# A change to a kernel

A Trainium2 kernel in raw Bass. Each change is traced through the code before it is run; then its result is given, and at the end why.

## The inputs

From the reference program:

~~~python
D_MODEL = 1024
BATCH = 1
SEQ = 512
DEPTH = 2
DEC_BATCH = 8
DEC_SEQ = 4
PAST_LEN = 2048
PAGE_SIZE = 128
N_HEADS = 8
N_KV_HEADS = 2
HEAD_DIM = D_MODEL // N_HEADS
KV_GROUP = N_HEADS // N_KV_HEADS
ROT_DIM = HEAD_DIM // 4
IDX_HEADS = 8
IDX_DIM = 64
IDX_ROT = IDX_DIM // 4
TOPK_MAX = 256
CONV_CH = D_MODEL
CONV_W = 3
D_FF = 4 * D_MODEL
N_META = 16
ROPE_THETA = 500000.0
QBLK = 128
LN_EPS = 1e-5
ALPHA = (2 * DEPTH) ** 0.25
BETA = (8 * DEPTH) ** -0.25
Q_W = N_HEADS * HEAD_DIM
KV_W = N_KV_HEADS * HEAD_DIM
IQ_W = IDX_HEADS * IDX_DIM
SPLITS = (Q_W, KV_W, KV_W, IQ_W, IDX_DIM, IDX_HEADS, CONV_CH, CONV_CH, CONV_CH, D_MODEL, D_MODEL)
P_TOTAL = Q_W + 2 * KV_W + IQ_W + IDX_DIM + IDX_HEADS + 3 * CONV_CH + 2 * D_MODEL
kernel_name = 'dsa_shortconv_gated_hybrid_step'
_drawn_inputs = setup_inputs
def setup_inputs(seed: int = 0) -> dict:
    key = jax.random.key(seed)
    ks = jax.random.split(key, 24)
    n_pages = PAST_LEN // PAGE_SIZE
    n_pool = (DEC_BATCH * n_pages * 5) // 4
    f32 = jnp.float32
    nrm = lambda k, s: jax.random.normal(k, s, f32)
    perm = jax.random.permutation(ks[0], n_pool)[:DEC_BATCH * n_pages]
    return {
        'x_prompt': nrm(ks[1], (BATCH, SEQ, D_MODEL)),
        'x_sample': nrm(ks[2], (DEC_BATCH, DEC_SEQ, D_MODEL)),
        'cache_k': nrm(ks[3], (DEPTH, n_pool, PAGE_SIZE, N_KV_HEADS, HEAD_DIM)),
        'cache_v': nrm(ks[4], (DEPTH, n_pool, PAGE_SIZE, N_KV_HEADS, HEAD_DIM)),
        'cache_idx_k': nrm(ks[5], (DEPTH, n_pool, PAGE_SIZE, IDX_DIM)),
        'state_conv': nrm(ks[6], (DEPTH, DEC_BATCH, CONV_W - 1, CONV_CH)),
        'page_table': perm.reshape(DEC_BATCH, n_pages).astype(jnp.int32),
        'meta_tokens': nrm(ks[7], (N_META, D_MODEL)),
        'w_in': nrm(ks[8], (DEPTH, D_MODEL, P_TOTAL)) * D_MODEL ** -0.5,
        'conv_w': nrm(ks[9], (DEPTH, CONV_W, CONV_CH)) * CONV_W ** -0.5,
        'w_attn_out': nrm(ks[10], (DEPTH, Q_W, D_MODEL)) * Q_W ** -0.5,
        'w_conv_out': nrm(ks[11], (DEPTH, CONV_CH, D_MODEL)) * CONV_CH ** -0.5,
        'w_o': nrm(ks[12], (DEPTH, D_MODEL, D_MODEL)) * (D_MODEL ** -0.5 * BETA),
        'ln1_g': 1.0 + 0.02 * nrm(ks[13], (DEPTH, D_MODEL)),
        'ln1_b': 0.02 * nrm(ks[14], (DEPTH, D_MODEL)),
        'w_up': nrm(ks[15], (DEPTH, D_MODEL, D_FF)) * D_MODEL ** -0.5,
        'w_down': nrm(ks[16], (DEPTH, D_FF, D_MODEL)) * (D_FF ** -0.5 * BETA),
        'ln2_g': 1.0 + 0.02 * nrm(ks[17], (DEPTH, D_MODEL)),
        'ln2_b': 0.02 * nrm(ks[18], (DEPTH, D_MODEL)),
    }
def setup_inputs(seed=0):
    import zlib
    import numpy as np
    out = dict(_drawn_inputs(seed))
    spreads = {}
    factors = {}
    for name, (base, spread) in spreads.items():
        noise = np.random.default_rng([zlib.crc32(name.encode()), seed]).standard_normal(out[name].shape)
        drawn = base * np.exp(spread * noise) if base else spread * noise
        out[name] = __import__('jax').numpy.asarray(drawn.astype(out[name].dtype))
    for name, factor in factors.items():
        out[name] = (out[name] * factor).astype(out[name].dtype)
    return out
~~~

## The kernel

This version passes the check below. Parts that the changes do not touch are left out, as marked.

~~~python
from contextlib import ExitStack, contextmanager
import concourse.bass as bass
from concourse import mybir
F32 = mybir.dt.float32
F32R = mybir.dt.float32r
BF16 = mybir.dt.bfloat16
I32 = mybir.dt.int32
U32 = mybir.dt.uint32
ACT = mybir.ActivationFunctionType
ALU = mybir.AluOpType
AX_X = mybir.AxisListType.X
P = 128
DM = 1024
KC = DM // P
DEPTH = 2
SEQ, N_META = 512, 16
RP = SEQ + N_META
NB, NS = 8, 4
RS = NB * NS
R = RP + RS
RH = R // 2
HEADS, KVH, HD = 8, 2, 128
# ... lines 23 to 27 left out
PAST, PAGE = 2048, 128
NPG = PAST // PAGE
TPP = PAST // P
KEYS_S = PAST + RS
# ... lines 32 to 34 left out
NG = DFF // DM
P_TOTAL = 7240
COL_Q, COL_K, COL_V, COL_QI, COL_KI = 0, 1024, 1280, 1536, 2048
# ... lines 38 to 48 left out
PTILES = TILES[:5]
# ... lines 50 to 56 left out
ORDER = (4, 0, 1, 2, 3)
# ... lines 58 to 67 left out
def apart(eng, started):
    eng.sem_inc(started, 1)
class Chain:
    def __init__(self, eng, sem, started):
        self.eng, self.sem, self.started, self.base, self.k = eng, sem, started, 0, 0
# ... lines 73 to 93 left out
def trunk_program(nc, a):
    with ExitStack() as ctx:
        def sb(name, shape, dt):
            return ctx.enter_context(nc.sbuf_tensor(name, shape, dt))
# ... lines 98 to 101 left out
        def at(name, shape, dt, off):
            return nc.alloc_sbuf_tensor_at(name, shape, dt, offset=off)
        BIG = KC * R * 4
        X = sb("X", [P, KC, R], F32)
        off_axh, off_axl, off_ahh, off_ahl = (arena(n, BIG) for n in ("r_axh", "r_axl", "r_ahh", "r_ahl"))
        AXh, AXl = at("AXh", [P, KC, R], F32R, off_axh), at("AXl", [P, KC, R], F32R, off_axl)
# ... lines 108 to 113 stand in the diff
        Q = at("Q", [P, KC, R], F32, off_q)
        SD = at("SD", [P, R], F32, off_q)
        RSTD = at("RSTD", [P, R], F32, off_q + 4 * R)
        XS, SS = at("XS", [P, R], F32, off_q + 8 * R), at("SS", [P, R], F32, off_q + 12 * R)
        off_sg = arena("r_sg", BIG)
        SG = at("SG", [P, KC, R], F32, off_sg)
# ... lines 120 to 138 left out
        KI, KD = at("KI", [P, R], F32, off_u + 8960), at("KD", [P, R], F32, off_u + 11200)
# ... lines 140 to 142 left out
        PP = [at(f"PP{i}", [P, RP], F32, off_u + 6688 + 2112 * i) for i in range(2)]
        PPT = [at(f"PPT{i}", [P, w], F32, off_u + 10912 + 2048 * i) for i, w in enumerate((512, 384))]
        MS = at("MS", [RS, KEYS_S], BF16, off_u)
# ... lines 146 to 148 left out
        NAT = [at(f"NAT{i}", [P, DM], F32, off_u + 4096 * i) for i in range(2)]
# ... lines 150 to 162 left out
        TKS = at("TKS", [RS, KEYS_S], F32, o)
        PS_S = at("PS_S", [P, KEYS_S], F32, off_m)
        O_S = at("O_S", [P, KV_W], F32, off_m + 8320)
        VT = at("VT", [P, KVH, R], F32, off_m)
        PALL = at("PALL", [P, P], F32, off_m + 1024)
        SCN = at("SCN", [P, P], F32, off_m + 2 * 4 * R)
        QIh = [at(f"QIh{c}", [P, RP], F32R, off_m + (8 * R + 4 * P + 4 * RP * c if c < 3 else 0)) for c in range(4)]
        SELF = at("SELF", [RS, 2, P], F32, off_m)
        SQ = at("SQ", [P, KC, RH], F32, off_m)
# ... lines 172 to 174 left out
        ident = sb("ident", [P, P], F32)
        identb = sb("identb", [P, P], BF16)
        caus = sb("caus", [P, P], F32)
        causb = sb("causb", [P, P], BF16)
        ones = sb("ones", [P, P], F32)
        selb = sb("selb", [RS, 2, P], BF16)
        expand = sb("expand", [P, P], F32)
        pick = sb("pick", [P, 2, RS], F32)
        newok = sb("newok", [RS, RS], F32)
# ... lines 184 to 187 left out
        WIB = sb("WIB", [P, 2, RS], F32)
# ... lines 189 to 192 left out
        top = sb("top", [P, 4, 8], F32)
        st = sb("st", [P, 16], F32)
        stp = sb("stp", [P, 2, 4], F32)
        eps, one = sb("eps", [P, 1], F32), sb("one", [P, 1], F32)
        PS = [ctx.enter_context(nc.psum_tensor(f"PS{s}", [P, 2, 512], F32)) for s in range(2)]
# ... lines 198 to 203 stand in the diff
        hi_done = [sem(f"hi_done{s}") for s in range(2)]
        lo_done = [sem(f"lo_done{s}") for s in range(2)]
        mm_done = [sem(f"mm_done{s}") for s in range(6)]
        half_mm, half_ea, half_ed, v1_ev = sem("half_mm"), sem("half_ea"), sem("half_ed"), sem("v1_ev")
        hid_ready = sem("hid_ready")
        evac_done = [sem(f"evac_done{s}") for s in range(2)]
# ... lines 210 to 217 stand in the diff
        qi_split = sem("qi_split")
        ki_t, ki_e, wi_mm, wib_ready = sem("ki_t"), sem("ki_e"), sem("wi_mm"), sem("wib_ready")
        kv_t, kv_e = sem("kv_t"), sem("kv_e")
        out_small = sem("out_small")
        out_k, out_v = [sem(f"out_k{i}") for i in range(2)], sem("out_v")
# ... lines 223 to 244 left out
        w_in_v = a["w_in"].rearrange("l (c p) n -> l p c n", p=P)
# ... lines 246 to 251 left out
        def rope_swap(half):
            return [(j + half) % (2 * half) if j < 2 * half else j for j in range(32)]
        @block.sync
        def _(sp):
            def load(s, n, src):
                sp.wait_ge(lo_done[s], n + 1)
# ... lines 258 to 269 stand in the diff
                for j, n in enumerate(("ln1_g", "ln1_b", "ln2_g", "ln2_b")):
                    sp.dma_start(PALL[56 * l + 8 * j:56 * l + 8 * j + 8, :],
# ... lines 272 to 285 stand in the diff
                load(0, use(0, 1), wcol(w_in_v, l, COL_QI + 2 * P))
                load(1, use(1, 1), wcol(w_in_v, l, COL_QI + 3 * P))
                load(0, use(0, 2), wcol(w_in_v, l, COL_KI))
                load(1, use(1, 2), wcol(w_in_v, l, COL_K))
                load(0, use(0, 3), wcol(w_in_v, l, COL_K + P))
                load(1, use(1, 3), wcol(w_in_v, l, COL_V))
                load(0, use(0, 4), wcol(w_in_v, l, COL_V + P))
                with sp.Fori(0, 4) as i:
                    for s in range(2):
                        load(s, l * USES[s] + (phase_use(s, QH) + i), wcol(w_in_v, l, COL_Q + s * P + i * (2 * P)))
                with sp.Fori(0, 4) as i:
                    for s in range(2):
                        load(s, l * USES[s] + (phase_use(s, GA) + i), wcol(w_in_v, l, COL_GA + s * P + i * (2 * P)))
                with sp.Fori(0, KC) as c:
                    for k, col in enumerate((COL_H, COL_CG, COL_BG, COL_GB)):
                        s, n = gate_use(k, c)
                        load(s, l * USES[s] + n, wcol(w_in_v, l, c * P + col))
                for name, ph in (("w_conv_out", CONV), ("w_attn_out", AO), ("w_o", WO)):
                    with sp.Fori(0, 4) as i:
                        for s in range(2):
                            load(s, l * USES[s] + (phase_use(s, ph) + i), wcol(w_views[name], l, s * P + i * (2 * P)))
                with sp.Fori(0, NG) as g:
                    with sp.Fori(0, 4) as i:
                        for s in range(2):
                            load(s, l * USES[s] + g * 8 + i + phase_use(s, MLP),
                                 wcol(w_views["w_up"], l, g * DM + i * (2 * P) + s * P))
                    with sp.Fori(0, 4) as i:
                        for s in range(2):
                            load(s, l * USES[s] + g * 8 + i + phase_use(s, MLP + 1),
                                 wcol(w_down_v, l * NG + g, i * (2 * P) + s * P))
                if l + 1 < DEPTH:
                    for s in range(2):
                        load(s, use(s, USES[s]), wcol(w_in_v, l + 1, COL_QI + P * s))
        @block.gpsimd
        def _(pool):
            def rest(s, n, slot):
                pool.wait_ge(hi_done[s], n + 1)
                pool.tensor_tensor(WL[slot][:, :, :], ST[s][:, :, :], WH[slot][:, :, :].bitcast(F32),
                                   ALU.subtract).then_inc(lo_done[s], 1)
# ... lines 325 to 330 left out
            for l in range(DEPTH):
                if l == 0:
                    pool.wait_ge(setup_t, 6)
# ... lines 334 to 343 left out
                pool.wait_ge(a_ready, l * READY + 16)
# ... lines 345 to 358 left out
                def gather(g, h, rows):
                    for b4 in range(4):
                        b = 4 * g + b4
                        pool.indirect_dma_start(KVB[h][b4][:].rearrange("p t d -> p (t d)"), None, rows,
# ... lines 363 to 390 left out
                def column_rests(ph, slots):
                    for t, slot in enumerate(slots):
# ... lines 393 to 400 left out
        def _(pe):
# ... lines 402 to 408 left out
            def unit(s, u, e, hi, lo, ready=None, slot=None, out=None, after=a_ready):
                slot, out = s if slot is None else slot, PS[s] if out is None else out
# ... lines 411 to 413 left out
                for k in range(KC):
                    if ready is not None:
                        pe.wait_ge(after, ready + k)
                    for x, y in ((WH[slot], hi), (WL[slot], hi), (WH[slot], lo)):
                        for h in range(2):
                            mm = pe.matmul(out[:, h, 0:RH], x[:, k, :], y[:, k, RH * h:RH * h + RH],
# ... lines 420 to 422 left out
            def half_unit(i, s, u, slot, ev, hi, lo, ready=None):
# ... lines 424 to 428 left out
                for k in range(KC):
                    if ready is not None:
                        pe.wait_ge(a_ready, ready + k)
                    mm = products(HALF[i % 4], slot, hi, lo, k, RH * h, RH * h + RH)
# ... lines 433 to 436 left out
            def half_mean(q):
                pe.wait_ge(xs_ready, q + 1)
                h = q % 2
                pe.matmul(PB[:, 2 * h, 0:RH], ones[:, :], XS[:, RH * h:RH * h + RH], start=True, stop=True
                          ).then_inc(ln_sum, 1)
            def half_var(q):
                pe.wait_ge(ln_red, q + 1)
# ... lines 444 to 460 stand in the diff
                    return l * USES[s] + n
                x0 = l * READY + 1
                def p1_half(i):
                    j = i % 6
                    ev = (half_ea, l * 24 + i - 3) if i > 3 else (half_ed, l * 24 + i - 3) if l > 0 else None
                    half_unit(i, j % 2, use(j % 2, j // 2), P1_SLOT[j], ev, AXh, AXl,
                              ready=x0 + KC * (i // 6) if j == 0 else None)
                for i in range(6):
                    p1_half(i)
                    if l > 0 and i == 0:
# ... lines 471 to 476 stand in the diff
                unit(0, use(0, 3), l * PAIR_USES, AXh, AXl, slot=2)
                pe.wait_ge(half_ea, l * 24 + 12)
                unit(1, use(1, 3), l * PAIR_USES, AXh, AXl, slot=4)
                unit(0, use(0, 4), None, AXh, AXl, slot=5, out=PB[:, 2:4, :])
                apart(pe, started)
                with pe.Fori(0, 4) as i:
                    for s in range(2):
                        unit(s, l * USES[s] + i + phase_use(s, QH), l * PAIR_USES + i + slot_use(QH), AXh, AXl)
                pe.wait_ge(ki_ready, l + 1)
                apart(pe, started)
                for t, (c0, n) in enumerate(TILES):
                    tr = pe.transpose(PB[0:n, 0, 80 * t:80 * t + 72], KI[0:72, c0:c0 + n], ident[0:72, 0:72])
                tr.then_inc(ki_t, 1)
                pe.matmul(PB[:, 1, 0:RS], expand[ID:ID + IH, :], KI[ID:ID + IH, RP:R], start=True, stop=True)
                pe.wait_ge(state_in, l * 16 + 16)
                pe.transpose(PB[:, 1, P:2 * P], SCN[:, :], ident[:, :]).then_inc(wi_mm, 1)
# ... lines 493 to 496 left out
                for t, (c0, n) in enumerate(TILES):
                    if t >= 2:
                        pe.wait_ge(kv_e, l * 6 + t - 1)
                    for h in range(KVH):
                        pe.transpose(PB[0:n, 2 + t % 2, P * h:P * h + P], KT[:, h, c0:c0 + n], ident[:, :])
                        tr = pe.transpose(PB[0:n, 2 + t % 2, 256 + P * h:256 + P * h + P], VT[:, h, c0:c0 + n],
                                          ident[:, :])
                    tr.then_inc(kv_t, 1)
# ... lines 505 to 508 left out
                for r in range(1, 5):
                    c0, n = PTILES[r]
                    for h in range(IH):
# ... lines 512 to 517 left out
                        hp = slice(ID * (h % 2), ID * (h % 2) + ID)
                        for k0 in range(0, KW[r], 512):
                            k1 = min(k0 + 512, KW[r])
                            for i, (x, y) in enumerate(((QIh[h // 2], KDh), (QIl[:, h // 2], KDh), (QIh[h // 2], KDl))):
                                mm = pe.matmul(PS[j % 2][0:n, k0 // 512, 0:k1 - k0], x[hp, c0:c0 + n], y[hp, k0:k1],
# ... lines 523 to 530 left out
                def ik_transposes(t):
# ... lines 532 to 534 left out
                    for i in range(4):
                        tok = 8 * jh + 2 * i
                        tr = pe.transpose(PB[:, j, P * i:P * i + P],
                                          IKB[g][:, j, tok:tok + 2, :].rearrange("p t d -> p (t d)"), ident[:, :])
                    tr.then_inc(kit_t, 1)
                for t in range(4):
                    ik_transposes(t)
                for q in range(4):
# ... lines 543 to 548 left out
                    for par in range(2):
                        for j in range(4):
                            mm = pe.matmul(PS[par][32 * j:32 * j + 32, jh, :],
# ... lines 552 to 564 left out
                for par in range(2):
                    for jh in range(2):
                        col = 512 * (2 * par + jh)
                        for g in range(2):
                            pe.matmul(PS[par][0:RS, jh, :], WIB[:, g, :], RELU_S[g][:, col:col + 512],
                                      start=(g == 0), stop=(g == 1))
                for g in range(2):
                    mm = pe.matmul(PB[0:RS, 1, 0:RS], WIB[:, g, :], RELU_S[g][:, PAST:KEYS_S],
# ... lines 573 to 576 left out
                with pe.Fori(0, 4) as i:
                    for s in range(2):
                        unit(s, l * USES[s] + i + phase_use(s, GA), l * PAIR_USES + i + slot_use(GA), AXh, AXl)
                pe.wait_ge(tks_ready, l + 1)
                pe.wait_ge(mp_ready, l + 1)
                for n in range(KVH):
                    apart(pe, started)
                    with pe.Fori(0, GRP) as i:
                        c = i + GRP * n
                        H = l * HEADS + c
                        def gate(k):
                            s, u = gate_use(k, c)
                            unit(s, l * USES[s] + u, l * PAIR_USES + gate_slot_use(k, c), AXh, AXl)
                        def p_logits(i):
                            r = ORDER[i]
                            c0, m = PTILES[r]
# ... lines 593 to 601 left out
                        def p_transposes(i):
# ... lines 603 to 608 left out
                            for kt in range(keys(r)):
                                k1 = min(P, KW[r] - P * kt)
                                tr = pe.transpose(PB[0:k1, 2, m * kt:m * kt + m], PP[i % 2][0:m, P * kt:P * kt + k1],
                                                  ident[0:m, 0:m])
                            tr.then_inc(pp_t, 1)
# ... lines 614 to 648 left out
                pe.transpose(PB[0:16, 0, P:2 * P], CSO[:, 16:18, :].rearrange("p r c -> p (r c)"),
                             ident[:, :]).then_inc(cso_t, 1)
# ... lines 651 to 662 left out
                for g in range(2):
                    def evacuated(t):
                        pe.wait_ge((kt_ea, kt_ed)[t % 2], l * 32 + 16 * g + t // 2 + 1)
                    def k_transposes(t):
# ... lines 667 to 672 left out
                        for j in range(4):
                            tr = pe.transpose(banks[t % 3][:, P * j:P * j + P],
                                              KVB[c // 2][b4][:, 4 * (c % 2) + j, HD * n:HD * n + HD], ident[:, :])
                        tr.then_inc(kt_t, 1)
# ... lines 677 to 705 left out
                    def pt_transposes(c):
# ... lines 707 to 710 left out
                        for j in range(w):
                            tr = pe.transpose(banks[c % 3][0:kn, P * j:P * j + P],
                                              PS_S[:, 512 * c + P * j:512 * c + P * j + kn], ident[:, :])
                        tr.then_inc(pt_t, 1)
                    for c in range(3):
                        pt_transposes(c)
                    for c in range(5):
# ... lines 718 to 720 left out
                        for j in range(w):
                            for b4 in range(4):
# ... lines 723 to 725 left out
                                vv = KVB[c // 2][b4][:, 4 * (c % 2) + j, :] if c < 4 else VN[0:RS, 5, :]
# ... lines 727 to 732 left out
                    for n in range(KVH):
                        tr = pe.transpose(PS[1][:, 1, P * n:P * n + P], O_S[:, HD * n:HD * n + HD], ident[:, :])
                    tr.then_inc(ot_t, 1)
                apart(pe, started)
                with pe.Fori(0, 4) as i:
                    for s in range(2):
                        unit(s, l * USES[s] + i + phase_use(s, AO), l * PAIR_USES + i + slot_use(AO), AXh, AXl,
# ... lines 740 to 746 left out
                def up_halves(i0, i1):
                    for i in range(i0, i1):
                        t = i % 6
                        half_unit(i, t % 2, use(t % 2, phase_use(t % 2, MLP) + t // 2), tail[t],
                                  (half_ea, l * 24 + 9 + i) if i > 3 else (half_ed, l * 24 + 9 + i), AXh, AXl,
# ... lines 752 to 768 left out
                for s in range(2):
                    pe.wait_ge(half_ea, l * 24 + 22 + 2 * s)
                    unit(s, use(s, phase_use(s, MLP) + 3), l * PAIR_USES + 34, AXh, AXl, slot=2 + s)
# ... lines 772 to 775 left out
                for g in range(NG - 1):
# ... lines 777 to 780 left out
                    with pe.Fori(0, 4) as i:
                        for s in range(2):
                            unit(s, l * USES[s] + i + phase_use(s, MLP + 2 + 2 * g), l * PAIR_USES + i + (39 + 8 * g), AXh, AXl)
# ... lines 784 to 795 left out
            for t, (c0, n) in enumerate([(16 + P * j, P) for j in range(4)] + [(RP, RS)]):
# ... lines 797 to 803 left out
                for c in range(KC):
                    tr = pe.transpose(PS[t % 2][0:n, c // 4, P * (c % 4):P * (c % 4) + P], X[:, c, c0:c0 + n], ident[:, :])
                tr.then_inc(y_t, 1)
        @block.scalar
        def _(act):
            def high(s, u, slot, w):
                act.wait_ge(loaded[s], u * 16 + 16)
                act.wait_ge(mm_done[slot], w + 1)
                act.copy(WH[slot][:, :, :], ST[s][:, :, :]).then_inc(hi_done[s], 1)
# ... lines 813 to 819 left out
            def p1_high(l, j):
                s, slot = j % 2, P1_SLOT[j]
                high(s, l * USES[s] + j // 2, slot, l * SLOT_USES[slot] + P1_SLOT_USE[j])
# ... lines 823 to 827 left out
            def ln_squares(q):
                h = q % 2
                for p in range(2):
                    act.wait_ge(ln_dev, 2 * q + p + 1)
                    act.activation(SQ[:, 4 * p:4 * p + 4, :], X[:, 4 * p:4 * p + 4, RH * h:RH * h + RH], ACT.Square
                                   ).then_inc(ln_sq, 1)
            def ln_root(q):
                h = q % 2
                act.wait_ge(ln_var, q + 1)
                act.activation(SD[:, RH * h:RH * h + RH], PB[:, 2 * h + 1, 0:RH], ACT.Sqrt, bias=eps[:, 0:1]).then_inc(ln_sd, 1)
            def ln_shift(q, c0, c1):
                h, j = q % 2, q // 2 % 2
                for c in range(c0, c1):
                    act.wait_ge(ln_norm, q * KC + c + 1)
# ... lines 842 to 861 stand in the diff
                    return l * USES[s] + n
                dsts = (QI[:, 0, :], QI[:, 1, :], QI[:, 2, :], QI[:, 3, :], KI[:, :], KT[:, 0, :])
                def p1_half(i):
                    half_done(l, 0, i, P1_SLOT[i % 6], 0)
                    h = i // 6
                    act.copy(dsts[i % 6][:, RH * h:RH * h + RH], HALF[i % 4]).then_inc(half_ea, 1)
# ... lines 868 to 883 left out
                p1_high(l, 6)
                p1_half(7)
                p1_half(8)
                p1_high(l, 7)
                p1_half(9)
                p1_high(l, 8)
# ... lines 890 to 894 left out
                for s, slot, dst in ((0, 2, KT[:, 1, :]), (1, 4, VT[:, 0, :])):
                    act.wait_ge(mm_done[slot], l * SLOT_USES[slot] + 3)
                    act.copy(halves(dst), PS[s][:, :, 0:RH]).then_inc(evac_done[s], 1)
                act.wait_ge(mm_done[5], l * SLOT_USES[5] + 3)
                act.copy(halves(VT[:, 1, :]), V1).then_inc(v1_ev, 1)
                apart(act, started)
                with act.Fori(0, 4) as i:
                    for s in range(2):
                        evac(s, l * USES[s] + i + phase_use(s, QH), l * SLOT_USES[s] + i + slot_use(QH),
                             lambda: act.copy(halves(Q[:, bass.ds(i * 2 + s, 1), :].rearrange("p o r -> p (o r)")),
                                              PS[s][:, :, 0:RH]))
                act.wait_ge(ki_t, l + 1)
                act.copy(WKN[:, 0:4, :], PB[:, 0, 0:320].rearrange("p (t d) -> p t d", t=4)[:, :, 0:72])
                act.copy(WKN[0:16, 4, :], PB[0:16, 0, 320:392])
                act.copy(WKN[0:RS, 5, :], PB[0:RS, 0, 400:472]).then_inc(ki_e, 1)
# ... lines 910 to 914 left out
                act.dma_start(a["o_iks"][l:l + 1].rearrange("o b s d -> (o b s) d"),
                              WKN[0:RS, 5, 0:ID]).then_inc(out_small, 16)
                for t, (c0, n) in enumerate(TILES):
# ... lines 918 to 920 left out
                    act.copy(KNS[t % 2][0:n, :], PB[0:n, 2 + t % 2, 0:256])
                    act.copy(VN[0:n, t, :], PB[0:n, 2 + t % 2, 256:512]).then_inc(kv_e, 1)
                    act.wait_ge(kv_e, l * 6 + t + 1)
                    apart(act, started)
                    if t < 5:
                        kd = a["o_k"][l:l + 1, 0, c0:c0 + n].rearrange("o r h d -> (o r) (h d)")
                        vd = a["o_v"][l:l + 1, 0, c0:c0 + n].rearrange("o r h d -> (o r) (h d)")
# ... lines 928 to 934 left out
                for r in range(1, 5):
                    n = PTILES[r][1]
                    for h in range(IH):
# ... lines 938 to 940 left out
                        act.activation(RELU_P[j % 2][0:n, 0:KW[r]],
                                       PS[j % 2][0:n].rearrange("p b k -> p (b k)")[:, 0:KW[r]],
                                       ACT.Relu).then_inc(sc_relu, 1)
                        j += 1
                def relu_group(g):
                    act.wait_ge(ss_step, l * 4 + 2 * g + 2)
                    for par in range(2):
                        e = act.activation(RELU_S[g][:, 1024 * par:1024 * par + 1024],
                                           PS[par][:, :, :].rearrange("p j t -> p (j t)"), ACT.Relu)
                    e.then_inc(ss_relu, 1)
                for t in range(16):
# ... lines 952 to 954 left out
                    act.copy(KIT[t % 4][:, :], PB[:, t % 4, :]).then_inc(kit_e, 1)
# ... lines 956 to 959 left out
                for g in range(2):
                    e = act.activation(RELU_S[g][:, PAST:KEYS_S], PB[:, 0, RS * g:RS * g + RS], ACT.Relu)
# ... lines 962 to 964 left out
                for par in range(2):
                    for jh in range(2):
                        e = act.copy(past[:, par, 4 * jh:4 * jh + 4, :],
                                     PS[par][0:RS, jh, :].rearrange("r (j p) -> r j p", j=4))
# ... lines 969 to 974 left out
                def minus_exp(s, u, w, dst, c):
                    evac(s, u, w, lambda: act.activation(halves(dst[:, bass.ds(c, 1), :].rearrange("p o r -> p (o r)")),
                                                         PS[s][:, :, 0:RH], ACT.Exp, scale=-1.0))
# ... lines 978 to 987 left out
                act.copy(QST[:, :], Q[:, 0, 0:RP]).then_inc(qst_done, 1)
                apart(act, started)
                with act.Fori(0, KC) as c:
# ... lines 991 to 1020 left out
                    def p_out(i):
                        c0, m = PTILES[ORDER[i]]
# ... lines 1023 to 1041 left out
                    act.copy(QST[:, :], Q[:, bass.ds((c + 1) % KC, 1), 0:RP].rearrange("p o r -> p (o r)")).then_inc(qst_done, 1)
# ... lines 1043 to 1050 left out
                act.copy(CSN[0:16, 1, :], PB[0:16, 0, P:2 * P]).then_inc(cso_e, 1)
# ... lines 1052 to 1062 left out
                for g in range(2):
                    for t in range(0, 32, 2):
# ... lines 1065 to 1067 left out
                        act.copy(KTR[t % 4][:, :], banks[t % 3]).then_inc(kt_ea, 1)
                    act.wait_ge(ls_max, l * 2 + g + 1)
                    for c in (4, 0, 1, 2, 3):
                        src, w = (PB[:, c, :], 512) if c < 4 else (PS[1][:, 1, 0:RS], RS)
                        act.activation(PS_S[:, 512 * c:512 * c + w], src, ACT.Exp, bias=st[:, 5:6], scale=SC_HD,
                                       accum_out=st[:, 6 + c:7 + c]).then_inc(ls_exp, 1)
                    act.wait_ge(ot_t, l * 2 + g + 1)
                    for n in range(KVH):
                        col = RP + NS * 4 * g
                        e = act.copy(Q[:, GRP * n:GRP * n + GRP, col:col + 4 * NS].rearrange("p h (b s) -> p b h s", s=NS),
                                     PS[1][:, 1, P * n:P * n + P].rearrange("p (b h s) -> p b h s", b=4, s=NS)
# ... lines 1079 to 1088 left out
                act.wait_ge(a_ready, l * READY + 40)
# ... lines 1090 to 1101 left out
                def up_half(i):
# ... lines 1103 to 1105 left out
                    h = slice(RH * (i // 6), RH * (i // 6) + RH)
# ... lines 1107 to 1128 left out
                def up_full(s, e, mm, slot, t, done):
                    act.wait_ge(mm_done[slot], mm)
                    act.wait_ge(hid_ready, done)
                    act.activation(halves(MT[s][:, :]), PS[s][:, :, 0:RH], ACT.Relu).then_inc(evac_done[s], 1)
# ... lines 1133 to 1152 left out
                def next_high(j):
                    if l + 1 < DEPTH:
                        p1_high(l + 1, j)
# ... lines 1156 to 1171 left out
            for t, (c0, n) in enumerate([(16 + P * j, P) for j in range(4)] + [(RP, RS)]):
# ... lines 1173 to 1175 left out
                act.copy(NAT[t % 2][0:n, :], PS[t % 2][0:n].rearrange("p b k -> p (b k)")).then_inc(y_e, 1)
                act.wait_ge(y_e, t + 1)
                dst = a["o_y"][0, P * t:P * t + P, :] if t < 4 else a["o_ys"].rearrange("b s d -> (b s) d")
                act.dma_start(dst, NAT[t % 2][0:n, :]).then_inc(out_y[t % 2], 16)
# ... lines 1180 to 1183 left out
        def apart_drain(eng):
            apart(eng, started)
            return eng.drain()
        @block.vector
        def _(dve):
            own = Chain(dve, dve_own, started)
            for s in range(2):
                dve.sem_inc(evac_done[s], 1)
            for q in (lp_exp, pp_t, op_mm, op_e):
                dve.sem_inc(q, 2)
# ... lines 1194 to 1200 stand in the diff
                return e
            own.link(dve.tensor_scalar(IDX[:, :], PTB[:, :], float(PAGE // TPP), SEG[:, 0:1], ALU.mult, ALU.add))
# ... lines 1203 to 1209 stand in the diff
            def chunk(t, c):
# ... lines 1211 to 1220 stand in the diff
                for p in range(2):
                    x = X[:, 4 * p:4 * p + 4, RH * h:RH * h + RH]
                    dve.tensor_tensor(x, x, PB[:, 2 * h, 0:RH].unsqueeze(1).to_broadcast([P, 4, RH]), ALU.subtract
                                      ).then_inc(ln_dev, 1)
            def ln_squares_sum(q):
# ... lines 1226 to 1229 left out
                dve.tensor_tensor(SS[:, RH * h:RH * h + RH], SQ[:, 0, :], SQ[:, 1, :], ALU.add).then_inc(ln_red, 1)
            def ln_inverse(q):
                rows = slice(RH * (q % 2), RH * (q % 2) + RH)
                dve.wait_ge(ln_sd, q + 1)
                own.link(dve.reciprocal(RSTD[:, rows], SD[:, rows]))
            def ln_scale(q, c0, c1, lows=True):
                h, j = q % 2, q // 2 % 2
                rows = slice(RH * h, RH * h + RH)
                for c in range(c0, c1 + 2 * (c1 == KC)):
                    if c < KC:
                        dve.scalar_tensor_tensor(X[:, c, rows], X[:, c, rows], PL[:, 16 * j + c:16 * j + c + 1], RSTD[:, rows],
                                                 ALU.mult, ALU.mult).then_inc(ln_norm, 1)
                    if c > 1 and lows:
                        dve.wait_ge(ln_aff, q * KC + c - 1)
                        dve.tensor_tensor(AXl[:, c - 2, rows], X[:, c - 2, rows], AXh[:, c - 2, rows].bitcast(F32),
                                          ALU.subtract).then_inc(a_ready, 1)
            for l in range(DEPTH):
# ... lines 1247 to 1281 left out
                apart_drain(dve).then_inc(kv_ready, 1)
                def in_parts(hi, lo, v):
                    own.link(dve.tensor_copy(hi, v))
                    return dve.tensor_tensor(lo, v, hi.bitcast(F32), ALU.subtract)
# ... lines 1286 to 1293 left out
                apart_drain(dve).then_inc(q_ready, 1)
# ... lines 1295 to 1302 left out
                for g in range(2):
                    e = dve.scalar_tensor_tensor(WIB[:, g, :], PB[:, 1, 0:RS], SC_WI, pick[:, g, :], ALU.mult, ALU.mult)
                e.then_inc(wib_ready, 1)
                j = 0
                for r in range(1, 5):
                    c0, n = PTILES[r]
# ... lines 1309 to 1321 left out
                for r in range(1, 5):
                    n = PTILES[r][1]
                    e = dve.scalar_tensor_tensor(TK[r][0:n, P * r:P * r + n], caus[0:n, 0:n], NEG_KEY,
# ... lines 1325 to 1440 left out
                apart_drain(dve).then_inc(cso_ready, 1)
# ... lines 1442 to 1451 left out
                with own.fori(4, 4) as i:
                    s_top()
                    s_take()
                    for s in range(2):
# ... lines 1456 to 1458 left out
                        dve.tensor_tensor(bb, PS[s][:, :, 0:RH], bb, ALU.mult).then_inc(evac_done[s], 1)
# ... lines 1460 to 1509 left out
                dve.tensor_tensor(AXl[:, :, RP:R], Q[:, :, RP:R], AXh[:, :, RP:R].bitcast(F32), ALU.subtract
                                  ).then_inc(a_ready, KC)
# ... lines 1512 to 1519 left out
                def xs_add(t, rows, last=None):
# ... lines 1521 to 1524 left out
                    else:
                        dve.tensor_tensor(XS[:, rows], XS[:, rows], X[:, t, rows], ALU.add).then_inc(xs_ready, 1)
# ... lines 1527 to 1531 left out
                def column_pair(e, w, scale):
                    for s in range(2):
                        dve.wait_ge(mm_done[s], l * SLOT_USES[s] + w + 2)
                        residual(halves(X[:, s, :]), PS[s][:, :, 0:RH], scale).then_inc(evac_done[s], 1)
                        dve.wait_ge(evac_done[s], l * PAIR_USES + e + 2)
                        xs_add(s, both)
                def column_half(group, i, scale, ws):
# ... lines 1539 to 1543 left out
                    t, rows = 2 + i % 6, slice(RH * (i // 6), RH * (i // 6) + RH)
                    residual(X[:, t, rows], HALF[i % 4], scale).then_inc(half_ed, 1)
# ... lines 1546 to 1562 left out
                def hidden(n, h, hh, hl):
                    dve.wait_ge(relu_h, l * 38 + n + 1)
                    own.link(dve.tensor_tensor(h, h, h, ALU.mult))
                    dve.tensor_tensor(hl, h, hh.bitcast(F32), ALU.subtract).then_inc(hid_ready, 1)
                def up_half(i):
                    rows = slice(RH * (i // 6), RH * (i // 6) + RH)
# ... lines 1569 to 1583 left out
                for g in range(NG - 1):
                    with own.fori(4, 0) as i:
                        for s in range(2):
# ... lines 1587 to 1589 left out
                            residual(x, PS[s][:, :, 0:RH], ALPHA if g == 0 else None).then_inc(evac_done[s], 1)
# ... lines 1591 to 1600 left out
def constants():
# ... lines 1602 to 1616 left out
    pick = np.zeros((P, 2, RS), f)
# ... lines 1618 to 1623 left out
    expand = np.zeros((P, P), f)
# ... lines 1625 to 1655 left out
~~~

## The check

Each version is built for the chip and then run in the instruction-level simulator with its race detector on. The run must end, and the outputs must be finite and agree with the reference within bounds. A version can fail by a data race, a semaphore race, a deadlock, NaN or inf, wrong values, a read of memory that it has not written, or a refusal by the build. The simulator fills memory that was never written with NaN and refuses most reads of bytes that still belong to an earlier tile. The race detector takes semaphore waits and drains, with what follows from them, as order. Queue order serves between TensorE's matmuls and transposes, except in the row-tile case below; on another engine it does not order a compute instruction's write after an earlier compute instruction's read, whatever the distance. It also counts as data races, when nothing orders them, two engines on one PSUM bank and 32-partition quadrant, reads included; two matmuls from different row tiles of one tiling mode into one bank and quadrant; and two Pool instructions in which different Q7 cores both read or both write the same 16 partitions, the cores being counted from each operand's start partition. A wait on an engine's compute instruction covers its earlier compute instructions. Most reads of SBUF or PSUM bytes last written under another tensor's name are refused, padding included.

## Change 1, to the kernel above

~~~diff
--- before.py
+++ after.py
@@ -108,6 +108,7 @@
         AHh, AHl = at("AHh", [P, KC, R], F32R, off_ahh), at("AHl", [P, KC, R], F32R, off_ahl)
         KVB = [[at(f"KVB{h}{b4}", [P, TPP // 2, KV_W], F32, (off_axh, off_axl, off_ahh, off_ahl)[2 * h + b4 // 2]
                    + b4 % 2 * (TPP // 2 * KV_W * 4)) for b4 in range(4)] for h in range(2)]
+        XIN = [at(f"XIN{t}", [P, DM], F32, off_ahh + 4096 * t) for t in range(6)]
         IKB = [at(f"IKB{g}", [P, 4, TPP, ID], F32, o) for g, o in enumerate((off_ahh, off_ahl))]
         RELU_S = [at(f"RELU_S{g}", [P, KEYS_S], F32, o) for g, o in enumerate((off_ahh, off_ahl))]
         off_q = arena("r_q", BIG)
@@ -198,6 +199,11 @@
         PB = ctx.enter_context(nc.psum_tensor("PB", [P, 4, 512], F32))
         HALF = [PS[i // 2][:, i % 2, 0:RH] for i in range(4)]
         V1 = PB[:, 2:4, 0:RH]
+        XT = [(0, 16)] + [(16 + P * j, P) for j in range(4)] + [(RP, RS)]
+        def x_banks(t):
+            return PS[t % 2] if t < 4 else PB[:, 2 * (t - 4):2 * (t - 4) + 2, :]
+        def x_rows(t, hb):
+            return x_banks(t)[:, hb, :].rearrange("p (c r) -> p c r", r=P)[:, :, 0:XT[t][1]]
         def sem(name):
             return ctx.enter_context(nc.semaphore(name))
         loaded = [sem(f"loaded{s}") for s in range(2)]
@@ -210,8 +216,8 @@
         started = sem("started")
         a_ready = sem("a_ready")
         dve_own = sem("dve_own")
-        const_in, x_in = sem("const_in"), [sem(f"x_in{i}") for i in range(2)]
-        setup_t, setup_e = sem("setup_t"), sem("setup_e")
+        const_in, id_in, x_in = sem("const_in"), sem("id_in"), [sem(f"x_in{t}") for t in range(6)]
+        setup_t, setup_e, setup_l = sem("setup_t"), sem("setup_e"), sem("setup_l")
         params_t = sem("params_t")
         idx_ready, tables_in, state_in, ik_in = sem("idx_ready"), sem("tables_in"), sem("state_in"), sem("ik_in")
         ki_ready, kv_ready, q_ready = sem("ki_ready"), sem("kv_ready"), sem("q_ready")
@@ -258,12 +264,14 @@
                 sp.dma_start(ST[s][:, :, :], src).then_inc(loaded[s], 16)
             def wcol(v, l, col):
                 return v[bass.ds(l, 1), :, :, bass.ds(col, P)].rearrange("o p c n -> (o p) c n")
+            for s in range(2):
+                load(s, 0, w_in_v[0, :, :, COL_QI + P * s:COL_QI + P * s + P])
             with nc.allow_non_contiguous_dma(reason="page ids, one word each"):
                 for j in range(NPG):
                     sp.dma_start(PTB[8 * j:8 * j + 8, :],
                                  a["page_table"][:, j:j + 1].rearrange("b j -> j b").to_broadcast([8, NB])
                                  ).then_inc(const_in, 16)
-            for t, n in ((ident, "c_ident"), (caus, "c_caus"), (expand, "c_expand"), (pick, "c_pick"),
+            for t, n in ((caus, "c_caus"), (expand, "c_expand"), (pick, "c_pick"),
                          (newok, "c_newok"), (SEG, "c_seg"), (SELF, "c_sel")):
                 sp.dma_start(t[:], a[n]).then_inc(const_in, 16)
             for l in range(DEPTH):
@@ -272,14 +280,6 @@
                                  a[n][l].rearrange("(c d) -> c d", d=P)).then_inc(const_in, 16)
                 sp.dma_start(PALL[56 * l + 32:56 * l + 56, :],
                              a["conv_w"][l].rearrange("j (c d) -> (j c) d", d=P)).then_inc(const_in, 16)
-            for s in range(2):
-                load(s, 0, w_in_v[0, :, :, COL_QI + P * s:COL_QI + P * s + P])
-            srcs = [(a["meta_tokens"], 16)] + [(a["x_prompt"][0, P * t:P * t + P, :], P) for t in range(4)]
-            srcs += [(a["x_sample"].rearrange("b s d -> (b s) d"), RS)]
-            for t, (src, n) in enumerate(srcs):
-                if t >= 2:
-                    sp.wait_ge(setup_t, t - 1)
-                sp.dma_start(NAT[t % 2][0:n, :], src).then_inc(x_in[t % 2], 16)
             for l in range(DEPTH):
                 def use(s, n):
                     return l * USES[s] + n
@@ -444,17 +444,16 @@
                 h = q % 2
                 pe.matmul(PB[:, 2 * h + 1, 0:RH], ones[:, :], SS[:, RH * h:RH * h + RH], start=True, stop=True
                           ).then_inc(ln_var, 1)
-            pe.wait_ge(const_in, 16 * (NPG + 7 + 10))
-            for t, (c0, n) in enumerate([(0, 16)] + [(16 + P * j, P) for j in range(4)] + [(RP, RS)]):
-                pe.wait_ge(x_in[t % 2], 16 * (t // 2 + 1))
-                if t >= 2:
+            pe.wait_ge(id_in, 16)
+            for t, (c0, n) in enumerate(XT):
+                pe.wait_ge(x_in[t], 16)
+                if 2 <= t < 4:
                     pe.wait_ge(setup_e, t - 1)
                 for c in range(KC):
-                    tr = pe.transpose(PS[t % 2][:, c // 4, P * (c % 4):P * (c % 4) + n],
-                                      NAT[t % 2][0:n, P * c:P * c + P], ident[0:n, 0:n])
+                    tr = pe.transpose(x_banks(t)[:, c // 4, P * (c % 4):P * (c % 4) + n],
+                                      XIN[t][0:n, P * c:P * c + P], ident[0:n, 0:n])
                 tr.then_inc(setup_t, 1)
-            pe.transpose(PB[:, 0, 0:112], PALL[0:112, :], ident[0:112, 0:112]).then_inc(params_t, 1)
-            pe.wait_ge(setup_e, 6)
+            pe.wait_ge(setup_e, 4)
             apart(pe, started)
             for l in range(DEPTH):
                 def use(s, n):
@@ -471,6 +470,10 @@
                         half_mean(4 * l - 1)
                     if l > 0 and i == 2:
                         half_var(4 * l - 1)
+                if l == 0:
+                    pe.wait_ge(const_in, 16 * (NPG + 6 + 10))
+                    pe.wait_ge(setup_e, 6)
+                    pe.transpose(PB[:, 0, 0:112], PALL[0:112, :], ident[0:112, 0:112]).then_inc(params_t, 1)
                 for i in range(6, 12):
                     p1_half(i)
                 pe.wait_ge(half_ea, l * 24 + 10)
@@ -842,20 +845,27 @@
                     x, b = X[:, c, RH * h:RH * h + RH], PL[:, 16 * j + 8 + c:16 * j + 9 + c]
                     act.activation(AXh[:, c, RH * h:RH * h + RH], x, ACT.Identity, bias=b)
                     act.activation(x, x, ACT.Identity, bias=b).then_inc(ln_aff, 1)
-            for j in range(2):
+            act.dma_start(ident[:, :], a["c_ident"]).then_inc(id_in, 16)
+            srcs = [(a["meta_tokens"], 16)] + [(a["x_prompt"][0, P * t:P * t + P, :], P) for t in range(4)]
+            srcs += [(a["x_sample"].rearrange("b s d -> (b s) d"), RS)]
+            for t, (src, n) in enumerate(srcs):
+                act.dma_start(XIN[t][0:n, :], src).then_inc(x_in[t], 16)
+            for t, (c0, n) in enumerate(XT):
+                if t == 2:
+                    for j in range(2):
+                        p1_high(0, j)
+                act.wait_ge(setup_t, t + 1)
+                for hb in range(2):
+                    act.copy(AXh[:, 4 * hb:4 * hb + 4, c0:c0 + n], x_rows(t, hb))
+                for hb in range(2):
+                    e = act.copy(X[:, 4 * hb:4 * hb + 4, c0:c0 + n], x_rows(t, hb))
+                e.then_inc(setup_e, 1)
+            for j in range(2, 6):
                 p1_high(0, j)
-            act.wait_ge(const_in, 16 * (NPG + 7 + 10))
+            act.wait_ge(const_in, 16 * (NPG + 6 + 10))
             act.copy(identb[:, :], ident[:, :])
             act.mul(causb[:, :], caus[:, :], NEG_MASK)
             act.copy(selb[:, :, :], SELF[:, :, :])
-            for t, (c0, n) in enumerate([(0, 16)] + [(16 + P * j, P) for j in range(4)] + [(RP, RS)]):
-                act.wait_ge(setup_t, t + 1)
-                for hb in range(2):
-                    e = act.copy(X[:, 4 * hb:4 * hb + 4, c0:c0 + n],
-                                 PS[t % 2][:, hb, :].rearrange("p (c r) -> p c r", r=P)[:, :, 0:n])
-                e.then_inc(setup_e, 1)
-            for j in range(2, 6):
-                p1_high(0, j)
             apart(act, started)
             for l in range(DEPTH):
                 def use(s, n):
@@ -1194,7 +1204,15 @@
             dve.memset(ones[:, :], 1.0 / DM)
             dve.memset(eps[:, :], EPS)
             dve.memset(one[:, :], 1.0)
-            dve.wait_ge(const_in, 16 * (NPG + 7 + 10))
+            for t, (c0, n) in enumerate(XT):
+                dve.wait_ge(setup_e, t + 1)
+                apart(dve, started)
+                dve.tensor_tensor(AXl[:, :, c0:c0 + n], X[:, :, c0:c0 + n], AXh[:, :, c0:c0 + n].bitcast(F32),
+                                  ALU.subtract).then_inc(setup_l, 1)
+                if t in (3, 5):
+                    dve.wait_ge(setup_l, t + 1)
+                    apart_drain(dve).then_inc(a_ready, KC)
+            dve.wait_ge(const_in, 16 * (NPG + 6 + 10))
             def half_rows():
                 for h in range(2):
                     e = dve.tensor_scalar(IDXH[:, h, :], IDX[:, :], 2.0, float(h), ALU.mult, ALU.add)
@@ -1203,7 +1221,6 @@
             half_rows().then_inc(idx_ready, 1)
             dve.wait_ge(params_t, 1)
             own.link(dve.tensor_copy(PTT[:, :], PB[:, 0, 0:112]))
-            dve.wait_ge(setup_e, 6)
             def split(hi, lo, src):
                 own.link(dve.tensor_copy(hi, src))
                 dve.tensor_tensor(lo, src, hi.bitcast(F32), ALU.subtract).then_inc(a_ready, 1)
@@ -1211,10 +1228,6 @@
                 return t[:, bass.ds(c, 1), :].rearrange("p o r -> p (o r)")
             def halves(v):
                 return v.rearrange("p (h r) -> p h r", h=2)
-            for h in range(2):
-                rows = slice(RH * h, RH * h + RH)
-                for c in range(KC):
-                    split(AXh[:, c, rows], AXl[:, c, rows], X[:, c, rows])
             def ln_center(q):
                 h = q % 2
                 dve.wait_ge(ln_sum, q + 1)
~~~

### Trace

1. The hunks, in order.
- XIN: six [128, 1024] F32 tiles at off_ahh + 4096·t.
- XT, x_banks, x_rows: tiles 0 to 3 in PS[t%2], tile 4 in PB banks 0-1, tile 5 in PB banks 2-3.
- Semaphores: id_in and setup_l are added, and x_in becomes six.
- SP: both first weight loads move to the front; ident leaves const_in; the NAT loads go.
- PE setup: waits on id_in, x_in[t] and setup_e; the PALL transpose moves behind p1_half(5) of layer 0.
- ACT: issues the ident and XIN DMAs, copies AXh and X from PSUM, and does p1_high(0,0..1) at t = 2.
- DVE: forms AXl per row tile and raises a_ready twice by 8; the old split loop and one setup_e wait go.

2. Space and names for XIN. R = 528 + 32 = 560 and BIG = 8·560·4 = 17920 bytes. XIN ends at 6·4096 = 24576, so tile 4 (16384 to 20480) and tile 5 run past r_ahh. The next arena in the printed order is r_ahl, so with consecutive arenas the overrun occupies its first 6656 bytes. The arena function is left out. Nothing printed writes either arena during setup; IKB, RELU_S, AHh/AHl and the second KVB half come later. PE reads `XIN[t][0:n, ...]`, exactly the rows the DMA filled under that name.

3. Could the IKB gather overwrite XIN while PE still reads it? Pool has `pool.wait_ge(setup_t, 6)` at l == 0, and the sixth setup_t covers all six tiles' transposes. idx_ready also comes after DVE saw setup_e 6. The gather lines themselves are left out, but either condition orders them.

4. Counts on const_in. Sixteen page-table DMAs, six tables (caus, expand, pick, newok, SEG, SELF) and 5·2 parameter DMAs make 32, so the full value is 512, equal to 16·(16+6+10). All three printed waiters use it. A waiter in left-out lines cannot be examined.
ident needs another path. PE waits `id_in, 16`; ACT reads ident for identb only after setup_t, which follows that PE wait. ACT is therefore ordered after the DMA too.

5. PSUM banks during setup. t=0 writes PS[0], t=1 PS[1]; t=2 waits setup_e ≥ 1 and t=3 waits ≥ 2, so the former ACT reads of those banks are complete. t=4 writes PB 0-1 and t=5 PB 2-3, both fresh. ACT reads t=4 from banks 0-1 while PE writes banks 2-3: different banks, and the Trainium skill's PSUM page says collisions are by bank and quadrant. Before p1_half(0) overwrites PS, PE has `setup_e, 4`, and t=0..3 are the only PS tiles. PALL goes into PB bank 0 after `setup_e, 6`. The K=16, K=32 and K=128 transposes all start at partition 0, so no two differ in row-tile position.

6. x_rows shapes. Bank hb viewed as [128, 4, 128] and cut to n matches the transposes' columns P·(c%4) to +n, with all 128 output partitions written. For t=0 that is 16 of each 128 columns; the unwritten ones are not read. ACT writes [128, 4, n] to AXh and X. F32R output from a copy or subtraction is legal in the same way as the AXh activation and AXl subtraction in the LN code.

7. Row coverage against a_ready. Tile ends are 16, 144, 272, 400, 528, 560. Half 0 is rows 0 to 279, half 1 rows 280 to 559.
p1_half(0) waits a_ready ≥ 1..8; p1_half(6) waits ≥ 9..16. DVE adds 8 after t=3, when 400 rows are ready, and 8 after t=5, when all 560 are. The total of 16 equals the former total, so later READY offsets hold.
Is AXl complete at the increment? `dve.wait_ge(setup_l, t + 1)` precedes the drain carrying the increment, so yes. AXh and X come from ACT; setup_e sits on the last X copy and covers the earlier copies, and DVE waited on it before incrementing a_ready. PE is ordered after ACT through DVE.

8. Deadlock search.
- ACT at t=2 waits on the first loads. SP issues those before everything else, on primed lo_done; the priming line is left out, but the removed order needed that same priming for these loads.
- PE t=2 and t=3 need setup_e 1 and 2, both posted before ACT reaches p1_high or at t=1. Tiles 4 and 5 then need only DMAs, so setup_t reaches 6, freeing Pool. Pool's rests free SP for the second loads, which p1_high(0,2..5) needs.
- PE i=4 and i=5 need half_ea 1 and 2 from ACT, which does them after const_in.

9. Does the delayed params_t close a cycle? DVE issues idx_ready before `dve.wait_ge(params_t, 1)`, and a_ready 16 before that. Thus a Pool wait on idx_ready or a_ready does not depend on p1_half(5). PE reaches PALL after p1_half(5), needing const_in 512 and setup_e 6, both independent of params_t. ACT's first evacuations write QI, KI and KT and, in the printed part, wait on nothing from DVE; some lines around them are left out. No printed wait closes a loop.

10. Can PALL's bytes be overwritten during its longer life? PALL occupies off_m + 1024 to 1536. QIh[3] (off_m to 2112) and VT overlap it. DVE writes QIh after its params_t wait. ACT writes VT after mm_done of slots 4 and 5, for matmuls PE issues behind the PALL transpose, and the Trainium skill's TensorE page states that matmuls complete in program order. SELF at off_m is read by ACT before its layer loop, ahead of the evacuations that QIh needs. No writer gets there first.

11. PB bank 0 after params. DVE copies PTT from it; PE next writes it in the KI transposes behind `ki_ready, l + 1`, downstream of DVE's linked copy. p1 halves use only PS, and V1 uses banks 2-3, already evacuated at setup_e 6.

12. Semaphore races. setup_e has ACT alone, setup_l DVE alone, and each x_in[t] one DMA, so no wait is met by a different increment. This also removes the sharing of one x_in by several tiles. The own-chain counts are kept by the Chain object, so removed links shift no printed literal.

13. Weighing. The riskiest new access is the matmul read of AXh/AXl written by two engines in row tiles; it is closed by `dve.wait_ge(setup_l, t + 1)` and the drain's a_ready increment at t = 3 and 5. The XIN overrun and the late PALL read are closed by setup_t 6 and params_t. What remains is in left-out lines: the arena layout and any further const_in waiter. The forecast is a pass.

Verdict before the run: it passes the check (chance of passing: 83 in 100).

### Result

The version passed the check. It also gave the right result on a Trainium2 chip.

## Why change 1 passed

A near version failed with a data race:

~~~text
PsumBankConflict: PSUM bank conflict (core 0): DVE READ(PS0) and the earlier Activation READ(PS0) both use PSUM bank 0, partitions 0-31, and nothing orders them: the earlier instruction is Activation instruction #10 and engine DVE is only synchronized with Activation instructions through #9.
Prior Instruction I-10653 : ACT TensorCopy out=[dt.float32@X_set:[[4480, 128], [560, 4], [1, 16]]] in=[dt.float32@PS0_set:[[1024, 128], [128, 4], [1, 16]]] 
Current Instruction I-13205 : DVE TensorTensor out=[dt.float32r@AXl_50_set:[[4480, 128], [560, 4], [1, 16]]] in=[dt.float32@PS0_set:[[1024, 128], [128, 4], [1, 16]], dt.float32@AXh_49_set:[[4480, 128], [560, 4], [1, 16]]] op=AluOpType.subtract 
~~~

From that version to this one (the hunks that bear on the fault; 3 others are left out):

~~~diff
--- before.py
+++ after.py
@@ -859,6 +857,5 @@
                 act.wait_ge(setup_t, t + 1)
                 for hb in range(2):
-                    e = act.copy(AXh[:, 4 * hb:4 * hb + 4, c0:c0 + n], x_rows(t, hb))
-                e.then_inc(setup_h, 1)
+                    act.copy(AXh[:, 4 * hb:4 * hb + 4, c0:c0 + n], x_rows(t, hb))
                 for hb in range(2):
                     e = act.copy(X[:, 4 * hb:4 * hb + 4, c0:c0 + n], x_rows(t, hb))
@@ -1209,10 +1206,8 @@
             dve.memset(one[:, :], 1.0)
             for t, (c0, n) in enumerate(XT):
-                dve.wait_ge(setup_h, t + 1)
+                dve.wait_ge(setup_e, t + 1)
                 apart(dve, started)
-                for hb in range(2):
-                    e = dve.tensor_tensor(AXl[:, 4 * hb:4 * hb + 4, c0:c0 + n], x_rows(t, hb),
-                                          AXh[:, 4 * hb:4 * hb + 4, c0:c0 + n].bitcast(F32), ALU.subtract)
-                e.then_inc(setup_l, 1)
+                dve.tensor_tensor(AXl[:, :, c0:c0 + n], X[:, :, c0:c0 + n], AXh[:, :, c0:c0 + n].bitcast(F32),
+                                  ALU.subtract).then_inc(setup_l, 1)
                 if t in (3, 5):
                     dve.wait_ge(setup_l, t + 1)
~~~

The easiest place to break is the low-part subtraction on DVE, which runs beside ACT's two rounds of copies out of the same PSUM banks. For each tile ACT issues two AXh copies from `x_rows(t, hb)`, then two X copies from the same banks, and `e.then_inc(setup_e, 1)` sits on the last X copy. DVE waits `dve.wait_ge(setup_e, t + 1)` and takes `X[:, :, c0:c0 + n]` in SBUF as its operand. It touches no PSUM here, and both X and AXh are complete.

The near version raised `setup_h` on the last AXh copy. DVE waited on that and read `x_rows(t, hb)` itself while ACT went on to the X copies. The message names the pair: ACT's copy of four runs of 16 columns from PS0 to X (I-10653, its instruction #10) and DVE's subtract reading PS0 (I-13205), with DVE synchronized only through #9, likely the last AXh copy. Two reads suffice: the check counts two engines on one bank and quadrant, reads included, and the Trainium skill's PSUM page says the same of ScalarE and VectorE reads. By that page the near version would also be at risk on a chip (not run).

PE is safe because `dve.wait_ge(setup_l, t + 1)` and the drain precede each a_ready increment of 8.

The trace in hindsight. The forecast was right. Step 7 comes nearest to the cause: it notes that setup_e rides the last X copy, covers the earlier copies, and is what DVE waits on. Step 5 checks PE against ACT in each bank but does not ask whether DVE also reads PSUM, the fault of the near version; step 13 ranks the matmul read as riskiest instead. Step 8 is incomplete: p1_high(0, 4) and p1_high(0, 5) use index 4//2 = 5//2 = 2, so the third loads are needed as well as the second. Steps 2, 3, 8, 9, 10, 11 and 12 lean on left-out lines (arena, Pool's gather, priming, the lines around ACT's evacuations, the writer of QIh, the increment of ki_ready, Chain). The pass settles the open doubts about the XIN overrun and other const_in waiters for the simulated run; the separate chip run gave the right result.

To carry over. When a change lets a second engine start on a tile that another engine is still copying out of PSUM, check whether it reads the bank or the SBUF copy, and whether its wait covers the other engine's last access to that bank; reads count too.
